# A change to a kernel

A Trainium2 kernel in Tile. Each change is traced through the code before it is run; then its result is given, and at the end why.

## The inputs

From the reference program:

~~~python
D_MODEL = 1024
BATCH = 1
SEQ = 512
DEPTH = 2
GRID_W = 64
HEAD_DIM = 64
NA_HEADS = (D_MODEL // 2) // HEAD_DIM
GQA_Q_HEADS = (D_MODEL // 2) // HEAD_DIM
GQA_KV_HEADS = GQA_Q_HEADS // 4
NA_KH_MAX = 8
NA_KW = 16
ROPE_THETA = 10000.0
Q_BLOCK = 128
NA_WIDTH = NA_HEADS * HEAD_DIM
GQA_WIDTH = GQA_Q_HEADS * HEAD_DIM
KV_WIDTH = GQA_KV_HEADS * HEAD_DIM
MIX_WIDTH = NA_WIDTH + GQA_WIDTH
IN_SPLITS = [NA_WIDTH, NA_WIDTH, NA_WIDTH, GQA_WIDTH, KV_WIDTH, KV_WIDTH]
IN_WIDTH = sum(IN_SPLITS)
IN_SPLIT_POINTS = [int(p) for p in np.cumsum(IN_SPLITS)[:-1]]
MEM_LEN = 256
MEM_HEADS = 4
MEM_HEAD_DIM = 128
MEM_WIDTH = MEM_HEADS * MEM_HEAD_DIM
D_FF = ((8 * D_MODEL // 3 + 127) // 128) * 128
CONV_W = 3
EPS = 1e-6
NEG_INF = -1e30
kernel_name = "hybrid_na_gqa_memxattn_convffn_encoder"
_drawn_inputs = setup_inputs
def setup_inputs(seed: int = 0) -> dict:
    key = jax.random.key(seed)
    ks = jax.random.split(key, 24)
    f32 = jnp.float32
    def normal(k, shape, scale):
        return jax.random.normal(k, shape, f32) * scale
    def gain(k, shape):
        return 1.0 + 0.02 * jax.random.normal(k, shape, f32)
    L = DEPTH
    return {
        "x": normal(ks[0], (BATCH, SEQ, D_MODEL), 1.0),
        "mem": normal(ks[1], (BATCH, MEM_LEN, D_MODEL), 1.0),
        "norm_mix": gain(ks[2], (L, D_MODEL)),
        "w_in": normal(ks[3], (L, D_MODEL, IN_WIDTH), D_MODEL ** -0.5),
        "na_rpb": normal(ks[4], (L, NA_HEADS, 2 * NA_KH_MAX - 1, 2 * NA_KW - 1), 0.1),
        "gqa_q_norm": gain(ks[5], (L, HEAD_DIM)),
        "gqa_k_norm": gain(ks[6], (L, HEAD_DIM)),
        "w_out": normal(ks[7], (L, MIX_WIDTH, D_MODEL), MIX_WIDTH ** -0.5),
        "norm_mem_q": gain(ks[8], (L, D_MODEL)),
        "norm_mem_kv": gain(ks[9], (L, D_MODEL)),
        "w_mem_q": normal(ks[10], (L, D_MODEL, MEM_WIDTH), D_MODEL ** -0.5),
        "w_mem_kv": normal(ks[11], (L, D_MODEL, 2 * MEM_WIDTH), D_MODEL ** -0.5),
        "w_mem_o": normal(ks[12], (L, MEM_WIDTH, D_MODEL), MEM_WIDTH ** -0.5),
        "norm_ffn": gain(ks[13], (L, D_MODEL)),
        "w_up": normal(ks[14], (L, D_MODEL, 2 * D_FF), D_MODEL ** -0.5),
        "conv_w": normal(ks[15], (L, CONV_W, 2 * D_FF), CONV_W ** -0.5),
        "conv_b": normal(ks[16], (L, 2 * D_FF), 0.02),
        "w_down": normal(ks[17], (L, D_FF, D_MODEL), D_FF ** -0.5),
        "norm_final": gain(ks[18], (D_MODEL,)),
    }
def setup_inputs(seed=0):
    import zlib
    import numpy as np
    out = dict(_drawn_inputs(seed))
    spreads = {}
    factors = {'norm_mix': 8.0,
     'na_rpb': 3.788,
     'gqa_q_norm': 8.0,
     'gqa_k_norm': 8.0,
     'norm_mem_q': 8.0,
     'norm_mem_kv': 8.0,
     'conv_b': 2.692,
     'norm_final': 2.91}
    for name, (base, spread) in spreads.items():
        noise = np.random.default_rng([zlib.crc32(name.encode()), seed]).standard_normal(out[name].shape)
        drawn = base * np.exp(spread * noise) if base else spread * noise
        out[name] = __import__('jax').numpy.asarray(drawn.astype(out[name].dtype))
    for name, factor in factors.items():
        out[name] = (out[name] * factor).astype(out[name].dtype)
    return out
~~~

## The kernel

This version passes the check below. Parts that the changes do not touch are left out, as marked.

~~~python
from contextlib import ExitStack
import numpy as np
import concourse.bass as bass
import concourse.tile as tile
from concourse import mybir
from concourse.masks import make_identity
from concourse._compat import with_exitstack
F32 = mybir.dt.float32
F32R = mybir.dt.float32r
AF = mybir.ActivationFunctionType
ALU = mybir.AluOpType
AX = mybir.AxisListType
PSUM = bass.MemoryType.PSUM
DRAM = bass.MemoryType.DRAM
P = 128
S = 512
D = 1024
DEPTH = 2
GW = 64
ROWS = 8
NB = S // P
KC = D // P
HD = 64
MEMN = 256
MB = MEMN // P
D_FF = 2816
NF = D_FF // P
GROUPS = [(0, 8), (8, 7), (15, 7)]
EPS = 1e-6
BIG = 3.0e38
MASKED = -1.0e30
WIN = [0, 64, 192, 256]
WTYPE = [0, 1, 1, 2]
NA_ORDER = [("q", 0), ("k", 0), ("q", 1), ("k", 1), ("v", 0), ("q", 2), ("k", 2), ("v", 1), ("q", 3), ("k", 3)]
G_MIX, G_MQ, G_MKV, G_FFN, CW, CB = 0, 8, 16, 24, 32, 32 + 6 * NF
NPAR = CB + 2 * NF
GQA_ORDER = ["k", 0, 1, "v", 2, 3]
NA_FILL = 2650
GQA_FILL = [3050] * 16 + [4500, 4500, 4500, 6000]
MEM_FILL = [1, 1, 1, 2, 1, 0, 0, 2, 0, 1, 2]
MEM_STEPS = [1, 0, 1, 1, 1, 1, 1, 1, 1] + [0] * 11
N_RAW, N_W, AHEAD, AHEAD_HELD, N_WARM, N_LATE, N_FIRST = 2, 4, 2, 5, 10, 4, 3
class InOrder:
    def __init__(self, tc, engine):
        self.tc, self.engine = tc, engine
    def __getattr__(self, name):
        op = getattr(self.engine, name)
        return lambda *a, **k: self.tc.keep_in_program_order(op(*a, **k))
class Counted(InOrder):
    ns = 0.0
    def matmul(self, out, lhsT, rhs, **k):
        n = 1
        for d in rhs.shape[1:]:
            n *= d
        self.ns += max(107.0, (n + 32) / 2.4)
        return self.tc.keep_in_program_order(self.engine.matmul(out, lhsT, rhs, **k))
class Free:
    def __init__(self, engine):
        self.engine = engine
    def __getattr__(self, name):
        return getattr(self.engine, name)
class PartsView:
    def __init__(self, parts, first):
        self.parts, self.first = parts, first
    def __getitem__(self, i):
        return self.parts[self.first + i]
class Late:
    def __init__(self):
        self.todo, self.ticking = [], False
    def __call__(self, n, fn):
        self.todo.append([n if self.ticking else n + 1, fn])
    def tick(self):
        for e in self.todo:
            e[0] -= 1
        now = [e for e in self.todo if e[0] <= 0]
        self.todo = [e for e in self.todo if e[0] > 0]
        self.ticking = True
        for _, fn in now:
            fn()
        self.ticking = False
    def flush(self):
        while self.todo:
            self.tick()
class Filler:
    def __init__(self, pe, late, *gens):
        self.pe, self.late, self.gens, self.owed, self.gate = pe, late, list(gens), 0.0, None
    def closed(self):
        return not self.gens or self.gate is not None and not self.gate()
    def step(self, n):
        while n > 0 and not self.closed():
            try:
                self.gate = next(self.gens[0])
                n -= 1
            except StopIteration:
                self.gens.pop(0)
            self.late.tick()
    def run(self, ns):
        self.owed += ns
        while self.owed > 0 and not self.closed():
            t = self.pe.ns
            self.step(1)
            self.owed -= self.pe.ns - t
    def finish(self):
        self.step(1 << 30)
        assert not self.gens
        self.late.flush()
def weave(n, steps, filler, quanta):
    last = max(st[0] for st in steps if st)
    for s in range(n + last):
        pieces = iter(quanta(s))
        for st in steps:
            if st is None:
                filler(next(pieces))
            elif 0 <= s - st[0] < n:
                st[1](s - st[0])
@with_exitstack
def encoder_kernel(ctx: ExitStack, tc: tile.TileContext, t: dict, out: bass.AP):
    nc = tc.nc
    PE, SP = Counted(tc, nc.tensor), InOrder(tc, nc.sync)
    late = Late()
    ACT_IN_ORDER = InOrder(tc, nc.scalar)
    ACT, DVE, POOL = Free(nc.scalar), Free(nc.vector), Free(nc.gpsimd)
    cpool = ctx.enter_context(tc.tile_pool(name="cpool", bufs=1))
    xpool = ctx.enter_context(tc.tile_pool(name="xpool", bufs=1))
    wpool = ctx.enter_context(tc.tile_pool(name="wpool", bufs=N_W))
    rpool = ctx.enter_context(tc.tile_pool(name="rpool", bufs=22))
    tpool = ctx.enter_context(tc.tile_pool(name="tpool", bufs=10))
    spool = ctx.enter_context(tc.tile_pool(name="spool", bufs=24))
    psum = ctx.enter_context(tc.tile_pool(name="psum", bufs=2, space=PSUM))
    uid = [0]
    def nm(s):
        uid[0] += 1
        return f"{s}_{uid[0]}"
    def rtile(shape, dt=F32R):
        return rpool.tile([P, *shape], dt, tag="r", name=nm("r"), padded_shape=[P, *pad(shape)])
    def pad(shape):
        n = 1
        for s in shape[1:]:
            n *= s
        return [1024 // n, *shape[1:]]
    def rpair():
        hl = rtile((2, S))
        return hl[:, 0, :], hl[:, 1, :]
    def tmp(shape=(S,)):
        return tpool.tile([P, *shape], F32, tag="t", name=nm("t"))
    def small(n):
        return spool.tile([P, n], F32, tag="s", name=nm("s"), padded_shape=[P, 16])
    def ps(tag, bufs):
        return psum.tile([P, S], F32, tag=tag, name=nm(tag), bufs=bufs)
    ps_mm = lambda: ps("mm", 4)
# ... lines 151 to 153 left out
    plan, raws, ready = [], [], []
    done = [0]
    def emit_raw():
        key, loads, nk, ncol, eng = plan[len(raws)]
        if eng[1:] == "x":
            raw = rtile((nk, ncol), F32)
        else:
            raw = wpool.tile([P, nk, ncol], F32, tag="raw", name=nm("raw"), bufs=N_RAW)
        for dst, src in loads:
            SP.dma_start(dst(raw), src)
        raws.append(raw)
    def emit_split(act=ACT, cuts=2):
# ... lines 166 to 173 left out
        else:
            hi = wpool.tile([P, nk, ncol], F32R, tag="hi", name=nm("hi"))
            lo = wpool.tile([P, nk, ncol], F32R, tag="lo", name=nm("lo"))
        for i in range(cuts):
            k = slice(nk * i // cuts, nk * (i + 1) // cuts)
            act.copy(hi[:, k], raw[:, k])
            (POOL if eng[0] == "P" else DVE).tensor_sub(lo[:, k], raw[:, k], f(hi)[:, k])
        ready.append((hi, lo))
    def get_w(key):
        n = done[0]
        assert plan[n][0] == key, (plan[n][0], key)
        ahead = n + 1 + AHEAD
        while ahead < min(len(plan), n + 1 + AHEAD_HELD) and plan[ahead][4][1:] == "r":
            ahead += 1
        while len(ready) < min(len(plan), ahead):
            while len(raws) < min(len(plan), len(ready) + N_RAW):
                emit_raw()
            emit_split()
        while len(raws) < min(len(plan), len(ready) + N_RAW):
            emit_raw()
        done[0] += 1
        w = ready[n]
        ready[n] = None
        return w
    def cols(key, w, k0, nk, c0, ncol, eng="P"):
        src = w[k0 * P : (k0 + nk) * P, c0 : c0 + ncol].rearrange("(k p) c -> p k c", p=P)
        if plan:
            loads = [(lambda r: r, src)]
        else:
            h = nk // 2
            loads = [(lambda r: r[:, :h], src[:, :h]), (lambda r: r[:, h:], src[:, h:])]
        plan.append((key, loads, nk, ncol, eng))
    def plan_up(l, j):
        cols(("up", j, 0), t["w_up"][l], 0, KC, P * j, P)
        cols(("up", j, 1), t["w_up"][l], 0, KC, D_FF + P * j, P)
    def plan_down(l, g):
        for m in range(KC):
            held = l + 1 == DEPTH and g + 1 == len(GROUPS) and m >= 2
            cols(("down", g, m), t["w_down"][l], *GROUPS[g], P * m, P, "Pr" if held else "P")
    def plan_memv(l, g):
        for kh in range(2):
            cols(("memv", g, kh), t["w_mem_kv"][l], 4 * kh, 4, 512 + 256 * g, 256)
    def plan_layer(l):
        w_in, w_out = t["w_in"][l], t["w_out"][l]
        for n, p in NA_ORDER:
            if n == "v":
                for kh in range(2):
                    cols((n, p, kh), w_in, 4 * kh, 4, 1024 + 256 * p, 256, "DP"[kh])
            else:
                eng = {("q", 0): "D", ("k", 0): "D", ("q", 1): "Dx"}.get((n, p), "P") if l == 0 else "P"
                cols((n, p), w_in, 0, KC, (0 if n == "q" else 512) + P * p, P, eng)
        for n, g in enumerate(GQA_ORDER):
            c = {"k": 2048, "v": 2176}.get(g)
            cols(("g", g), w_in, 0, KC, 1536 + P * g if c is None else c, P)
        for mp in range(4):
            cols(("outn", mp), w_out, 0, 4, 256 * mp, 256, "P")
        for m in range(4):
            cols(("memk", m), t["w_mem_kv"][l], 0, KC, P * m, P)
        for g in range(2):
            plan_memv(l, g)
        for mp in range(4):
            c = slice(256 * mp, 256 * mp + 256)
            plan.append((("outg", 0, mp), [
                (lambda r: r[0:64], w_out[512:768, c].rearrange("(k p) c -> p k c", p=64)),
                (lambda r: r[64:128], w_out[768:1024, c].rearrange("(k p) c -> p k c", p=64)),
            ], 4, 256, "P"))
        for h in range(4):
            cols(("memq", h), t["w_mem_q"][l], 0, KC, P * h, P)
        for mp in range(4):
            cols(("memo", 0, mp), t["w_mem_o"][l], 0, 4, 256 * mp, 256)
        for g, (j0, nj) in enumerate(GROUPS):
            for j in range(j0 + (g > 0), j0 + nj):
                plan_up(l, j)
            if g + 1 < len(GROUPS):
                plan_up(l, j0 + nj)
            plan_down(l, g)
    for l in range(DEPTH):
        plan_layer(l)
    def mm3(ps, ah, al, bh, bl, start, stop):
        PE.matmul(ps, ah, bh, start=start, stop=False)
        PE.matmul(ps, ah, bl, start=False, stop=False)
        PE.matmul(ps, al, bh, start=False, stop=stop)
    def gemm_T(ps, w, ops, ks, first, last, c=slice(0, P)):
        wh, wl = w
        for k in ks:
            mm3(ps, wh[:, k, c], wl[:, k, c], *ops[k], k == first, k == last)
    xT = [xpool.tile([P, S], F32, tag=f"x{c}", name=f"xT{c}") for c in range(KC)]
    par = cpool.tile([P, DEPTH, NPAR], F32, name="par")
    ones = cpool.tile([P, 1], F32, name="ones")
# ... lines 263 to 269 left out
    qkg = cpool.tile([P, DEPTH, 2], F32, name="qkg")
    gfin = cpool.tile([P, KC], F32, name="gfin")
    def load_parameters():
        SP.dma_start(par[:, 0, 8:], t["par"][:, 0, 8:])
        SP.dma_start(par[:, 1], t["par"][:, 1])
        SP.dma_start(qkg, t["qkg"])
        SP.dma_start(gfin, t["gfin"])
    ident = cpool.tile([P, P], F32, name="ident")
    make_identity(nc, ident)
    pairs = cpool.tile([P, 2], F32, name="pairs")
    nc.vector.memset(pairs, 0.0)
    for j in range(2):
        nc.vector.memset(pairs[64 * j : 64 * j + 64, j : j + 1], 1.0)
    mhalf = cpool.tile([P, 16], F32, name="mhalf")
    nc.vector.memset(mhalf, -0.5)
    def rsqrt(src, n, scale):
        v = small(n)
        DVE.tensor_scalar(v, src, scale, EPS, op0=ALU.mult, op1=ALU.add)
        r = small(n)
        POOL.tensor_tensor(r, v, mhalf[:, :n], op=ALU.pow)
        return r
    def row_rep(rstd, n, tag, bufs):
        pr = ps_t()
        for b in range(n):
            PE.matmul(pr[:, b * P : (b + 1) * P], rstd[:, b : b + 1].to_broadcast([P, P]), ident,
                      start=True, stop=True)
        rep = tpool.tile([P, n * P], F32, tag=tag, name=nm(tag), bufs=bufs)
        ACT.copy(rep, pr[:, : n * P])
        return rep
    class Norm:
        def __init__(self, gcol=None, l=None, cols=slice(0, S)):
            self.gcol, self.l, self.acc, self.last, self.cols, self.n = gcol, l, None, None, cols, cols.stop - cols.start
            if gcol is not None:
                self.hi, self.lo = [xpool.tile([P, KC, S], F32R, tag="xg", name=nm("xg"), bufs=2) for _ in range(2)]
                self.ops = [(self.hi[:, c, :], self.lo[:, c, :]) for c in range(KC)]
        def close(self, c, pm):
            DVE.tensor_add(pm, pm, xT[c])
            self.operand(c, src=pm)
            ACT.copy(xT[c], pm)
            self.square(c, src=pm)
        def operand(self, c, act=ACT, src=None):
            src = xT[c] if src is None else src
            g = par[:, self.l, self.gcol + c : self.gcol + c + 1]
            hi, lo = self.ops[c]
            act.activation(hi, src, AF.Copy, scale=g)
            DVE.scalar_tensor_tensor(lo, src, g, f(hi), op0=ALU.mult, op1=ALU.subtract)
        def square(self, c, act=ACT, eng=None, src=None):
            sq = tmp((self.n,))
            act.activation(sq, xT[c][:, self.cols] if src is None else src, AF.Square)
            eng = eng or (POOL if self.gcol is not None and c < KC - 1 else DVE)
            if self.acc is None:
                self.acc = sq
            elif c == KC - 1 and self.gcol is None:
                self.last = sq
            elif c == 1:
                acc = tpool.tile([P, self.n], F32, tag="acc", name=nm("acc"), bufs=1)
                eng.tensor_add(acc, self.acc, sq)
                self.acc = acc
            else:
                eng.tensor_add(self.acc, self.acc, sq)
        def stat(self):
            pv = ps_t()
            nb = self.n // P
            for b in range(nb):
                bs = slice(b * P, b * P + P)
                PE.matmul(pv[:, b : b + 1], self.acc[:, bs], ones, start=True, stop=self.last is None)
                if self.last is not None:
                    PE.matmul(pv[:, b : b + 1], self.last[:, bs], ones, start=False, stop=True)
            self.rstd = rsqrt(pv[:, 0:nb], nb, 1.0 / D)
        def spread(self):
            self.rep = row_rep(self.rstd, self.n // P, "rep", 1)
    def split_psum(hi, lo, ps, scale=None):
        if scale is None:
            ACT.copy(hi, ps)
            DVE.tensor_sub(lo, ps, f(hi))
        else:
            ACT.mul(hi, ps, scale)
            DVE.scalar_tensor_tensor(lo, ps, scale, f(hi), op0=ALU.mult, op1=ALU.subtract)
    def normalise(e, sums, col, eng=DVE):
        eng.tensor_scalar(e, e, sums[:, col : col + 1], 1.0, op0=ALU.mult, op1=ALU.mult)
    def fold(out, po, cs):
        th, o32 = tmp((2, 256)), tmp((256,))
        rows = [slice(64 * j, 64 * j + 64) for j in range(2)]
        for j, r in enumerate(rows):
            ACT.copy(th[r, j], po[64:128, j])
        for j, r in enumerate(rows):
            DVE.tensor_add(o32[r], po[0:64, j], th[r, j])
        ACT.copy(out[0][:, cs], o32)
        POOL.tensor_sub(out[1][:, cs], o32, f(out[0][:, cs]))
    def split_out(o32):
        hi, lo = rpair()
        ACT.copy(hi, o32)
        POOL.tensor_sub(lo, o32, f(hi))
        return hi, lo
    def load_mem():
        raw = [rtile((4, MEMN), F32) for _ in range(2)]
        for i in range(2):
            SP.dma_start(raw[i], t["memT"][i * 512 : (i + 1) * 512, :].rearrange("(k p) n -> p k n", p=P))
        return raw
    mops = []
    def memory_prepare(l, raw=None):
        mops.clear()
        if raw is None:
            raw = load_mem()
            yield
            yield
        for c in range(KC):
            if c % 2 == 0:
# ... lines 378 to 386 left out
    mem_rstd = cpool.tile([P, MB], F32, name="mem_rstd")
    mem_rep = cpool.tile([P, MEMN], F32, name="mem_rep")
# ... lines 389 to 391 left out
        acc = tmp((2, MEMN))
# ... lines 393 to 405 left out
        pr = ps_t()
# ... lines 407 to 414 left out
    nn = Norm(G_MIX, 0)
# ... lines 416 to 421 left out
    for l in range(DEPTH):
# ... lines 423 to 425 left out
        def load_bias(p):
            bias[p] = [rtile((4, 256), F32) for _ in range(2)]
            for j in range(2):
                SP.dma_start(bias[p][j][:, 0:3, :], t["bias"][l, 2 * p + j])
        def project_first():
            w, pms = {}, {}
            for u, k0, k1 in ((0, 0, 2), (1, 0, 2), (0, 2, 4), (1, 2, 4), (2, 0, 4), (0, 4, 6),
                              (1, 4, 6), (2, 4, 6), (0, 6, 8), (1, 6, 8), (2, 6, 8)):
                if u not in w:
                    w[u], pms[u] = get_w(NA_ORDER[u]), ps_mm()
                gemm_T(pms[u], w[u], xg, range(k0, k1), 0, KC - 1)
            load_bias(0)
            load_parameters()
            mix.stat()
            def evict():
                mix.spread()
                for u in range(3):
                    split_qk(*NA_ORDER[u], pms[u])
            late(1, evict)
            yield
        qk, held = {}, []
        def project_qk(n, p):
            w = get_w((n, p))
            pm = ps_mm()
            gemm_T(pm, w, xg, range(0, 4), 0, KC - 1)
            yield
            gemm_T(pm, w, xg, range(4, 8), 0, KC - 1)
            if (n, p) == ("q", 0):
                mix.stat()
                held.append(pm)
            elif (n, p) == ("k", 0):
                mix.spread()
                split_qk("q", 0, held.pop())
                split_qk("k", 0, pm)
            else:
                split_qk(n, p, pm)
            yield
        def split_qk(n, p, pm):
            if n == "q":
                DVE.scalar_tensor_tensor(pm, pm, HD**-0.5, mix.rep, op0=ALU.mult, op1=ALU.mult)
                st = rtile((2, S))
                qk[n, p] = [st[:, j] for j in range(2)]
                split_q(pm, st)
                return
            DVE.tensor_mul(pm, pm, mix.rep)
            kt = [rtile((2, S)) for _ in range(2)]
            qk[n, p] = [kt[j][:, part] for part in range(2) for j in range(2)]
            split_k(pm, kt, (l, p) == (0, 0))
        def split_k(pm, kt, near):
            rows = [(slice(64 * j, 64 * j + 64), slice(64 - 64 * j, 128 - 64 * j)) for j in range(2)]
            for k, (r, o) in zip(kt, rows):
                ACT.copy(k[r, 0], pm[r])
                if near:
                    ACT.copy(k[o, 0], pm[r])
            for k, (r, o) in zip(kt, rows):
                DVE.tensor_sub(k[r, 1], pm[r], f(k[r, 0]))
                if near:
                    DVE.tensor_sub(k[o, 1], pm[r], f(k[r, 0]))
            def double():
                for k, (r, o) in zip(kt, rows):
                    SP.dma_start(f(k[o]), f(k[r]))
            if not near:
                late(1, double)
        def split_q(pm, st):
            halves = [(st[:, j], slice(64 * j, 64 * j + 64), slice(64 - 64 * j, 128 - 64 * j)) for j in range(2)]
            for v, r, o in halves:
                ACT.copy(v[r], pm[r])
            for v, r, o in halves:
                DVE.tensor_sub(v[o], pm[r], f(v[r]))
        vblk = [None, None]
        def project_v(g):
            w = [get_w(("v", g, kh)) for kh in range(2)]
            vs = [rtile((2, 4, P)) for _ in range(4)]
            vblk[g] = {P * b: vs[b // 2][:, b % 2] for b in range(NB)}
            vblk[g].update({P * b + 64: vs[2 + b // 2][:, b % 2] for b in range(NB - 1)})
            for b in range(NB):
                pm = ps_mm()[:, :256]
                bs = slice(b * P, b * P + P)
# ... lines 504 to 506 left out
                v = vblk[g][P * b]
                split_psum(v[:, :, 0:HD], v[:, :, HD:P], pm.rearrange("p (h d) -> p h d", d=HD), mix.rstd[:, b : b + 1])
                if b > 0:
                    o = vblk[g][P * b - 64]
                    ACT.copy(o[0:64], vblk[g][P * b - P][64:128])
                    ACT.copy(o[64:128], v[0:64])
                yield
        na = {}
        parts = [None] * 8
        def na_scores(u):
            p, bp = divmod(u, 2)
            if bp == 0 and p + 1 < 4:
                load_bias(p + 1)
            qst, kst = qk["q", p], qk["k", p]
            sc = [ps_s().rearrange("p (i n) -> p i n", i=2) for _ in range(2)]
            for i in range(2):
                b = 2 * bp + i
                qs, ks = slice(b * P, b * P + P), slice(WIN[b], WIN[b] + 256)
                for j in range(2):
                    for part in range(2):
                        PE.matmul(sc[j][:, i, :], qst[j][:, qs], kst[2 * part + j][:, ks], start=part == 0, stop=part == 1)
            nmx, sums = small(4), small(4)
            es = [tmp((2, 256)) for _ in range(2)]
            for j in range(2):
                for i in range(2):
# ... lines 532 to 542 left out
        def na_normalise(u):
            es, sums = na[u]
            DVE.reciprocal(sums, sums)
            for j in range(2):
                for i in range(2):
                    if i or j:
                        normalise(es[j][:, i, :], sums, 2 * j + i, POOL)
                    else:
                        ACT.activation(es[j][:, i, :], es[j][:, i, :], AF.Copy, scale=sums[:, 2 * j + i : 2 * j + i + 1])
            na[u] = es
        def na_transpose(u):
            es = na[u]
            pts = []
            for j in range(2):
                tr = ps_t()
                for i in range(2):
                    for c in range(2):
                        PE.transpose(tr[:, (2 * i + c) * P : (2 * i + c + 1) * P], es[j][:, i, c * P : (c + 1) * P], ident)
                pt = rtile((2, S))
                split_psum(pt[:, 0, :], pt[:, 1, :], tr)
                pts.append(pt)
            na[u] = pts
        o32s = {}
        def na_values(u):
            p, bp = divmod(u, 2)
            pts = na.pop(u)
            if bp == 0:
                o32s[p] = tmp()
            th, tt = tmp((2, 2, P)), tmp((2, 2, P))
            for j in range(2):
                po = ps_mm().rearrange("p (i n q) -> p i n q", i=2, n=2)
                for i in range(2):
                    b = 2 * bp + i
                    for c in range(2):
                        PE.matmul(po[:, i], vblk[p // 2][WIN[b] + P * c][:, 2 * (p % 2) + j, :],
                                  pts[j][:, :, (2 * i + c) * P : (2 * i + c + 1) * P], start=c == 0, stop=c == 1)
                r = slice(64 * j, 64 * j + 64)
# ... lines 580 to 582 left out
            if bp == 1:
                parts[p] = split_out(o32s.pop(p))
                bias[p] = None
                del qk["q", p], qk["k", p]
# ... lines 587 to 589 left out
        def gqa_tables():
            for i in range(2):
                POOL.tensor_mul(gtab[0][:, i], gtab[0][:, i], mix.rep)
            r2.append(small(NB))
            POOL.tensor_mul(r2[0], mix.rstd, mix.rstd)
        def gqa_project(g):
            w = get_w(("g", g))
            pm = ps_mm()
            for h in range(2):
                gemm_T(pm, w, xg, range(4 * h, 4 * h + 4), 0, KC - 1)
                if h == 0:
                    yield
            if g == "v":
                gqa_v(pm)
            else:
                gqa_rope(g, pm)
            yield
        def gqa_v(pm):
            u = tmp()
            DVE.tensor_mul(u, pm, mix.rep)
            def turn():
                tr = ps_t()
                for b in range(NB):
                    PE.transpose(tr[:, b * P : (b + 1) * P], u[:, b * P : (b + 1) * P], ident)
                gvt.append(rtile((NB, 2, P)))
                split_psum(gvt[0][:, :, :, 0:HD], gvt[0][:, :, :, HD:P], tr.rearrange("p (b h d) -> p b h d", b=NB, h=2))
            late(1, turn)
        def gqa_rope(g, pm):
            gain = qkg[:, l, 0:1] if g != "k" else qkg[:, l, 1:2]
            xs, xr, sq = tmp(), tmp(), tmp()
            ACT.activation(xs, pm, AF.Copy, scale=gain)
            ACT.activation(sq, pm, AF.Square)
            DVE.scalar_tensor_tensor(pm, pm, gain, gtab[0][:, 0], op0=ALU.mult, op1=ALU.mult)
            def rotate():
                for i in range(4):
                    SP.dma_start(xr[32 * i : 32 * i + 32], xs[32 * (i ^ 1) : 32 * (i ^ 1) + 32])
                POOL.tensor_mul(xr, xr, gtab[0][:, 1])
                u = tmp()
                DVE.tensor_add(u, pm, xr)
                pv = ps_t()
                for b in range(NB):
                    PE.matmul(pv[:, 2 * b : 2 * b + 2], sq[:, b * P : (b + 1) * P], pairs, start=True, stop=True)
                v, r = small(2 * NB), small(2 * NB)
                DVE.tensor_tensor(v.rearrange("p (b j) -> p b j", j=2), pv[:, 0 : 2 * NB].rearrange("p (b j) -> p b j", j=2),
                                  r2[0].unsqueeze(2).to_broadcast([P, NB, 2]), op=ALU.mult)
                DVE.tensor_scalar(v, v, *((1.0 / HD, EPS) if g == "k" else (1.0, EPS * HD)), op0=ALU.mult, op1=ALU.add)
                POOL.tensor_tensor(r, v, mhalf[:, : 2 * NB], op=ALU.pow)
                rows = tmp()
                POOL.tensor_copy(rows.rearrange("p (b d) -> p b d", d=HD), r.unsqueeze(2).to_broadcast([P, 2 * NB, HD]))
                late(1, lambda: norm(u, rows))
            def norm(u, rows):
                pr = ps_mm()
                for b in range(NB):
                    PE.matmul(pr[:, b * P : (b + 1) * P], rows[:, b * P : (b + 1) * P], ident, start=True, stop=True)
                DVE.tensor_mul(pr, u, pr)
                if g == "k":
                    gk.extend(rtile((2, S)) for _ in range(2))
                    split_k(pr, gk, False)
                else:
                    gq[g] = rtile((2, S))
                    split_q(pr, gq[g])
            late(1, rotate)
        ga, gpt = {}, {}
        def gqa_scores(u):
            i, b = divmod(u, NB)
            qs = slice(b * P, b * P + P)
            assert gq[i] is not None and gk and gvt
            sc = [ps_s() for _ in range(2)]
            for j in range(2):
                for part in range(2):
                    PE.matmul(sc[j], gq[i][:, j, qs], gk[j][:, part], start=part == 0, stop=part == 1)
            nmx, sums = small(2), small(2)
            es = []
            for j in range(2):
                c = slice(j, j + 1)
                DVE.tensor_reduce(nmx[:, c], sc[j], axis=AX.X, op=ALU.max, negate=True)
                e = tmp()
                ACT.activation(e, sc[j], AF.Exp, bias=nmx[:, c], accum_out=sums[:, c])
                es.append(e)
            ga[u] = es, sums
        def gqa_normalise(u):
            es, sums = ga[u]
            DVE.reciprocal(sums, sums)
            for j in range(2):
                normalise(es[j], sums, j, POOL)
            ga[u] = es
        def gqa_transpose_p(u):
            es = ga.pop(u)
            ib = u % 2
            if ib == 0:
                w = xpool.tile([P, KC, S], F32R, tag="xg", name=nm("xg"), bufs=2)
                w = w.rearrange("p (j n a) q -> p j n (a q)", j=2, n=2)
                gpt[u // 2] = [[w[:, j, n].rearrange("p (b i q) -> p b i q", i=2, q=P) for n in range(2)] for j in range(2)]
            for j in range(2):
                tr = ps_t()
                for k in range(NB):
                    PE.transpose(tr[:, k * P : (k + 1) * P], es[j][:, k * P : (k + 1) * P], ident)
                hi, lo = (v[:, :, ib, :] for v in gpt[u // 2][j])
                split_psum(hi, lo, tr.rearrange("p (k n) -> p k n", n=P))
        gpo, whole = {}, [False] * 4
        def gqa_values(u, j):
            if u % 2 == 0:
# ... lines 692 to 695 left out
            po, pts = gpo[u], gpt[u // 2]
            for k in range(NB):
                for n in range(2):
                    PE.matmul(po[:, j], gvt[0][:, k, j, :], pts[j][n][:, k].rearrange("p i n -> p (i n)"),
                              start=k == 0 and n == 0, stop=k == NB - 1 and n == 1)
            if j == 0:
                return
            del gpo[u], gpt[u // 2]
            if bp == 0:
                parts[4 + i] = rpair()
            fold(parts[4 + i], po, slice(256 * bp, 256 * bp + 256))
            whole[i] = bp == 1
        def out_na():
            for m in range(KC):
                if m % 2 == 0:
                    w = get_w(("outn", m // 2))
                pm = ps_mm()
                c = slice(P * (m % 2), P * (m % 2) + P)
                gemm_T(pm, w, parts[0:4], range(0, 2), 0, 3, c)
                yield
                gemm_T(pm, w, parts[0:4], range(2, 4), 0, 3, c)
                DVE.tensor_add(xT[m], xT[m], pm)
                yield
        def close_rows(name, ops, ready, norm):
            w = [get_w((name, 0, m)) for m in range(2)]
            rows = []
            yield lambda: ready(1)
            for m in range(3):
                rows.append((ps_mm(), w[m // 2], slice(P * (m % 2), P * (m % 2) + P)))
                gemm_T(*rows[m][:2], ops, range(2), 0, 3, rows[m][2])
                yield
            yield lambda: ready(2)
            for pm, ws, c in rows:
                gemm_T(pm, ws, ops, [2], 0, 3, c)
            yield lambda: ready(3)
            norm = norm()
            for m in range(KC):
                if m < 3:
                    pm, ws, c = rows[m]
                    gemm_T(pm, ws, ops, [3], 0, 3, c)
                else:
                    if m >= 4 and m % 2 == 0:
                        w.append(get_w((name, 0, m // 2)))
                    pm = ps_mm()
                    gemm_T(pm, w[m // 2], ops, range(4), 0, 3, slice(P * (m % 2), P * (m % 2) + P))
                norm.close(m, pm)
        memk, memv = [], []
        def memory_keys():
            yield lambda: len(mops) == KC
            for h in range(4):
                if h % 2 == 0:
                    kt = rtile((2, 2, MEMN))
                    memk.extend((kt[:, i, 0, :], kt[:, i, 1, :]) for i in range(2))
                pm = ps_mm()[:, :MEMN]
                gemm_T(pm, get_w(("memk", h)), mops, range(KC), 0, KC - 1)
                u = tmp((MEMN,))
                DVE.tensor_mul(u, pm, mem_rep)
                ACT.copy(memk[h][0], u)
                DVE.tensor_sub(memk[h][1], u, f(memk[h][0]))
                yield
        def memory_values(g):
            if g == 0:
                memv.extend(rpair() for _ in range(MB))
            w = [get_w(("memv", g, kh)) for kh in range(2)]
            for b in range(MB):
                pm = ps_mm()[:, :256]
                bs = slice(b * P, b * P + P)
                for k in range(KC):
                    wh, wl = (v[:, k % 4, :] for v in w[k // 4])
                    mm3(pm, mops[k][0][:, bs], mops[k][1][:, bs], wh, wl, k == 0, k == KC - 1)
                c = slice(256 * g, 256 * g + 256)
                split_psum(memv[b][0][:, c], memv[b][1][:, c], pm, mem_rstd[:, b : b + 1])
                yield
        if l > 0:
            load_bias(0)
        units = [project_v(p) if n == "v" else project_qk(n, p) for n, p in NA_ORDER]
        nns = []
        attn_fill = Filler(
            PE, late, *([project_first(), *units[3:]] if l == 0 else units), *[gqa_project(g) for g in GQA_ORDER],
            out_na(), memory_keys(), memory_values(0), memory_values(1), close_rows("outg", PartsView(parts, 4), lambda k: whole[k], lambda: nns.append(Norm(G_MQ, l)) or nns[0]))
        attn_fill.step(N_FIRST if l == 0 else N_FIRST + 5)
        def na_quanta(s):
            if s == 3:
                gtab.append(rtile((2, S), F32))
                SP.dma_start(gtab[0], t["rope"])
                gqa_tables()
            return [NA_FILL] * 3
        weave(8, [(2, na_transpose), None, (1, na_normalise), (0, na_scores), None, (2, na_values), None], attn_fill.run, na_quanta)
        ms = Filler(PE, late, mem_stat() if l == 0 else memory_prepare(l))
        def gqa_quanta(s):
            ms.step(MEM_STEPS[s])
            return [GQA_FILL[s]]
        weave(4 * NB, [(2, gqa_transpose_p), (1, gqa_normalise), (0, gqa_scores), (3, lambda u: gqa_values(u, 0)),
                       (4, lambda u: gqa_values(u, 1)), None], attn_fill.run, gqa_quanta)
        attn_fill.finish()
        nn = nns[0]
        mq = nn
        mqs, ma, mpt, mo, unscaled = [None] * 4, {}, {}, [None] * 4, []
        def mem_query(h, pm):
            DVE.scalar_tensor_tensor(pm, pm, 128.0**-0.5, mq.rep, op0=ALU.mult, op1=ALU.mult)
            mqs[h] = rpair()
            split_psum(*mqs[h], pm)
        def mem_project(*heads):
            ws, pms = {}, {}
            for ks in (range(0, KC - 2, 2), range(KC - 2, KC, 2)):
                for h in heads:
                    if h not in ws:
                        ws[h], pms[h] = get_w(("memq", h)), ps_mm()
                    for k in ks:
                        gemm_T(pms[h], ws[h], mq.ops, range(k, k + 2), 0, KC - 1)
                        if k + 2 == KC and unscaled is not None:
                            unscaled.append((h, pms[h]))
                        elif k + 2 == KC:
                            mem_query(h, pms[h])
                        yield
        def mem_scores(u):
            h, bp = divmod(u, 2)
            sc = ps_s().rearrange("p (i n) -> p i n", i=2)
            for i in range(2):
                qs = slice((2 * bp + i) * P, (2 * bp + i + 1) * P)
                mm3(sc[:, i, :], *(v[:, qs] for v in mqs[h]), *memk[h], True, True)
            nmx, sums = small(2), small(2)
            DVE.tensor_reduce(nmx, sc, axis=AX.X, op=ALU.max, negate=True)
            e = tmp((2, 256))
            for i in range(2):
                ACT.activation(e[:, i, :], sc[:, i, :], AF.Exp, bias=nmx[:, i : i + 1], accum_out=sums[:, i : i + 1])
            ma[u] = e, sums
        def mem_normalise(u):
            e, sums = ma[u]
            DVE.reciprocal(sums, sums)
            for i in range(2):
                normalise(e[:, i, :], sums, i)
            ma[u] = e
        def mem_transpose(u):
            h, bp = divmod(u, 2)
            e = ma.pop(u)
            if bp == 0:
                mpt[h] = [rtile((2, NB, P)) for _ in range(2)]
            tr = ps_t()
            for i in range(2):
                for c in range(2):
                    PE.transpose(tr[:, (2 * c + i) * P : (2 * c + i + 1) * P], e[:, i, c * P : (c + 1) * P], ident)
            hi, lo = (v[:, :, 2 * bp : 2 * bp + 2, :] for v in mpt[h])
            split_psum(hi, lo, tr.rearrange("p (c i n) -> p c i n", c=2, i=2))
        def mem_values(u):
            h, bp = divmod(u, 2)
            if bp == 0:
                return
            ph, pl = mpt.pop(h)
            po = ps_mm()
            for c in range(2):
                vh, vl = (v[:, h * P : (h + 1) * P] for v in memv[c])
                mm3(po, vh, vl, ph[:, c].rearrange("p b n -> p (b n)"), pl[:, c].rearrange("p b n -> p (b n)"), c == 0, c == 1)
            mo[h] = rpair()
            split_psum(*mo[h], po)
        nn = Norm(G_FFN, l)
        fill = Filler(PE, late, mem_project(0, 1), mem_project(2), mem_project(3), close_rows("memo", mo, lambda k: mo[k] is not None, lambda: nn))
        fill.step(7)
        mq.stat()
        fill.step(2)
        mq.spread()
        for h, pm in unscaled:
            mem_query(h, pm)
        unscaled = None
        fill.step(1)
        weave(8, [(2, mem_transpose), (1, mem_normalise), (0, mem_scores), (3, mem_values), None], fill.step,
              lambda s: [MEM_FILL[s]])
        fill.finish()
        ffn = nn
        acts = {}
        def up_project(j, side):
            pm = ps_mm()
            gemm_T(pm, get_w(("up", j, side)), ffn.ops, range(KC), 0, KC - 1)
            return pm
        def up_first():
            ws, us = [], []
            for side in range(2):
                ws.append(get_w(("up", 0, side)))
                us.append(ps_mm())
                gemm_T(us[side], ws[side], ffn.ops, range(KC - 1), 0, KC - 1)
            for side in range(2):
                gemm_T(us[side], ws[side], ffn.ops, [KC - 1], 0, KC - 1)
                if side == 0:
                    ffn.stat()
            us1 = [up_project(1, 0)]
            ffn.spread()
            up_finish(0, us)
            us1.append(up_project(1, 1))
            up_finish(1, us1)
        def up(j):
            up_finish(j, [up_project(j, side) for side in range(2)])
        def up_finish(j, us):
            for side in range(2):
                u = tmp()
                DVE.tensor_mul(u, us[side], ffn.rep)
                us[side] = u
            cs = []
            for side in range(2):
                ch = side * NF + j
                u = us[side]
                w = [par[:, l, CW + i * 2 * NF + ch : CW + i * 2 * NF + ch + 1] for i in range(3)]
                cc = tmp()
                ACT.activation(cc, u, AF.Identity, bias=par[:, l, CB + ch : CB + ch + 1], scale=w[1])
                for wi, dst, src in (
# ... lines 900 to 933 left out
        def down_last(g):
# ... lines 935 to 937 left out
            def scale(half, m):
                xc = xT[m][:, 256 * half : 256 * half + 256]
                POOL.tensor_scalar(xc, xc, gfin[:, m : m + 1], 1.0, op0=ALU.mult, op1=ALU.mult)
            def finish(norm):
                norm.spread()
                y = [rtile((4, 256), F32) for _ in range(2)]
                for k in range(KC):
                    yk, xk = y[k // 4][:, k % 4], xT[k][:, norm.cols]
                    if k in scaled:
                        POOL.tensor_mul(yk, xk, norm.rep)
                    else:
                        DVE.scalar_tensor_tensor(yk, xk, gfin[:, k : k + 1], norm.rep, op0=ALU.mult, op1=ALU.mult)
                for k in range(0, KC, 2):
                    SP.dma_start(out[k * P : (k + 2) * P, norm.cols].rearrange("(k p) n -> p k n", p=P),
                                 y[k // 4][:, k % 4 : k % 4 + 2])
# ... lines 953 to 991 left out
def _head_order():
    return np.arange(HD).reshape(2, 2, HD // 4).transpose(1, 0, 2).reshape(HD)
def _rope_tables():
    tok = np.arange(S)
    col, row = tok // ROWS, tok % ROWS
    pos = np.stack([row, col], axis=-1).astype(np.float32)
    nf = HD // 4
    inv = np.float32(10000.0) ** (-np.arange(nf, dtype=np.float32) / np.float32(nf))
    ang = (pos[:, :, None] * inv.astype(np.float32)).astype(np.float32)
    c, s = np.cos(ang).reshape(S, 2 * nf).T, np.sin(ang).reshape(S, 2 * nf).T
    tab = np.stack([np.concatenate([c, c, c, c]), np.concatenate([-s, s, -s, s])], axis=1)
    return np.ascontiguousarray(tab.astype(np.float32))
def _in_order():
    order = _head_order()
    heads = [1536 + HD * h for p in range(4) for h in (p, p + 4)] + [2048, 2048 + HD]
    return np.concatenate([np.arange(1536), *[h + order for h in heads], np.arange(2176, 2304)])
def _bias_index():
    q = np.arange(P)
    k = np.arange(256)
    ro = (k % ROWS)[None, :] - (q % ROWS)[:, None] + ROWS - 1
    ci = np.empty((P, 3, 256), np.int64)
    for y, (q0, k0) in enumerate(((0, 0), (16, 8), (48, 32))):
        qc, kc = q0 + q // ROWS, k0 + k // ROWS
        s0 = np.clip(qc - 8, 0, GW - 16)[:, None]
        dc = kc[None, :] - qc[:, None]
        ci[:, y] = np.where((kc >= s0) & (kc < s0 + 16), dc + 15, 31)
    return np.broadcast_to(ro[:, None, :], ci.shape), ci
def kernel(**inputs):
# ... lines 1020 to 1022 left out
    L = DEPTH
    def chunks(v):
        return v.reshape(L, -1, P).transpose(2, 0, 1)
    order = _head_order()
    arrays = {
# ... lines 1028 to 1034 left out
        "qkg": np.stack([np.tile(a[n][:, order], 2).T for n in ("gqa_q_norm", "gqa_k_norm")], axis=2),
# ... lines 1036 to 1044 left out
    t = {n[3:]: nc.dram_tensor(n, v.shape, mybir.dt.from_np(v.dtype), kind="ExternalInput").ap() for n, v in arrays.items()}
    out = nc.dram_tensor("out_0", (D, S), F32, kind="ExternalOutput").ap()
# ... lines 1047 to 1052 left out
~~~

## The check

Each version is built for the chip and then run in the instruction-level simulator with its race detector on. The run must end, and the outputs must be finite and agree with the reference within bounds. A version can fail by a data race, a semaphore race, a deadlock, NaN or inf, wrong values, a read of memory that it has not written, or a refusal by the build. The simulator fills memory that was never written with NaN and refuses most reads of bytes that still belong to an earlier tile. Tile gives a tile its slot at its first write; tiles of one tag take their slots in the order in which the code first writes them, while other ready work may be reordered; a deadlock over slots is found when the kernel is built.

## Change 1, to the kernel above

~~~diff
--- before.py
+++ after.py
@@ -31,15 +31,15 @@
 MASKED = -1.0e30
 WIN = [0, 64, 192, 256]
 WTYPE = [0, 1, 1, 2]
-NA_ORDER = [("q", 0), ("k", 0), ("q", 1), ("k", 1), ("v", 0), ("q", 2), ("k", 2), ("v", 1), ("q", 3), ("k", 3)]
+NA_ORDER = [("q", 0), ("k", 0), ("q", 1), ("k", 1), ("v", 0), ("q", 2), ("k", 2), ("q", 3), ("k", 3), ("v", 1)]
 G_MIX, G_MQ, G_MKV, G_FFN, CW, CB = 0, 8, 16, 24, 32, 32 + 6 * NF
 NPAR = CB + 2 * NF
 GQA_ORDER = ["k", 0, 1, "v", 2, 3]
 NA_FILL = 2650
-GQA_FILL = [3050] * 16 + [4500, 4500, 4500, 6000]
+GQA_FILL = [2950] * 16 + [3000, 3000, 3000, 2900]
 MEM_FILL = [1, 1, 1, 2, 1, 0, 0, 2, 0, 1, 2]
 MEM_STEPS = [1, 0, 1, 1, 1, 1, 1, 1, 1] + [0] * 11
-N_RAW, N_W, AHEAD, AHEAD_HELD, N_WARM, N_LATE, N_FIRST = 2, 4, 2, 5, 10, 4, 3
+N_RAW, N_W, AHEAD, AHEAD_HELD, N_WARM, N_LATE, N_FIRST = 3, 4, 2, 5, 10, 4, 3
 class InOrder:
     def __init__(self, tc, engine):
         self.tc, self.engine = tc, engine
@@ -229,14 +229,15 @@
             cols(("outn", mp), w_out, 0, 4, 256 * mp, 256, "P")
         for m in range(4):
             cols(("memk", m), t["w_mem_kv"][l], 0, KC, P * m, P)
-        for g in range(2):
-            plan_memv(l, g)
+        plan_memv(l, 0)
         for mp in range(4):
             c = slice(256 * mp, 256 * mp + 256)
             plan.append((("outg", 0, mp), [
                 (lambda r: r[0:64], w_out[512:768, c].rearrange("(k p) c -> p k c", p=64)),
                 (lambda r: r[64:128], w_out[768:1024, c].rearrange("(k p) c -> p k c", p=64)),
             ], 4, 256, "P"))
+            if mp == 0:
+                plan_memv(l, 1)
         for h in range(4):
             cols(("memq", h), t["w_mem_q"][l], 0, KC, P * h, P)
         for mp in range(4):
@@ -322,7 +323,7 @@
             elif c == KC - 1 and self.gcol is None:
                 self.last = sq
             elif c == 1:
-                acc = tpool.tile([P, self.n], F32, tag="acc", name=nm("acc"), bufs=1)
+                acc = tmp((self.n,))
                 eng.tensor_add(acc, self.acc, sq)
                 self.acc = acc
             else:
@@ -485,7 +486,7 @@
                 for k, (r, o) in zip(kt, rows):
                     SP.dma_start(f(k[o]), f(k[r]))
             if not near:
-                late(1, double)
+                late(2, double)
         def split_q(pm, st):
             halves = [(st[:, j], slice(64 * j, 64 * j + 64), slice(64 - 64 * j, 128 - 64 * j)) for j in range(2)]
             for v, r, o in halves:
@@ -613,7 +614,7 @@
                     PE.transpose(tr[:, b * P : (b + 1) * P], u[:, b * P : (b + 1) * P], ident)
                 gvt.append(rtile((NB, 2, P)))
                 split_psum(gvt[0][:, :, :, 0:HD], gvt[0][:, :, :, HD:P], tr.rearrange("p (b h d) -> p b h d", b=NB, h=2))
-            late(1, turn)
+            late(2, turn)
         def gqa_rope(g, pm):
             gain = qkg[:, l, 0:1] if g != "k" else qkg[:, l, 1:2]
             xs, xr, sq = tmp(), tmp(), tmp()
@@ -636,7 +637,7 @@
                 POOL.tensor_tensor(r, v, mhalf[:, : 2 * NB], op=ALU.pow)
                 rows = tmp()
                 POOL.tensor_copy(rows.rearrange("p (b d) -> p b d", d=HD), r.unsqueeze(2).to_broadcast([P, 2 * NB, HD]))
-                late(1, lambda: norm(u, rows))
+                late(3, lambda: norm(u, rows))
             def norm(u, rows):
                 pr = ps_mm()
                 for b in range(NB):
@@ -648,7 +649,7 @@
                 else:
                     gq[g] = rtile((2, S))
                     split_q(pr, gq[g])
-            late(1, rotate)
+            late(2, rotate)
         ga, gpt = {}, {}
         def gqa_scores(u):
             i, b = divmod(u, NB)
@@ -716,25 +717,28 @@
                 gemm_T(pm, w, parts[0:4], range(2, 4), 0, 3, c)
                 DVE.tensor_add(xT[m], xT[m], pm)
                 yield
-        def close_rows(name, ops, ready, norm):
-            w = [get_w((name, 0, m)) for m in range(2)]
-            rows = []
+        def close_rows(name, n, ops, ready, norm, *between):
+            w, rows = [], []
             yield lambda: ready(1)
-            for m in range(3):
+            for m in range(n):
+                if m % 2 == 0:
+                    w.append(get_w((name, 0, m // 2)))
                 rows.append((ps_mm(), w[m // 2], slice(P * (m % 2), P * (m % 2) + P)))
                 gemm_T(*rows[m][:2], ops, range(2), 0, 3, rows[m][2])
                 yield
             yield lambda: ready(2)
             for pm, ws, c in rows:
                 gemm_T(pm, ws, ops, [2], 0, 3, c)
+            for gen in between:
+                yield from gen
             yield lambda: ready(3)
             norm = norm()
             for m in range(KC):
-                if m < 3:
+                if m < n:
                     pm, ws, c = rows[m]
                     gemm_T(pm, ws, ops, [3], 0, 3, c)
                 else:
-                    if m >= 4 and m % 2 == 0:
+                    if m // 2 == len(w):
                         w.append(get_w((name, 0, m // 2)))
                     pm = ps_mm()
                     gemm_T(pm, w[m // 2], ops, range(4), 0, 3, slice(P * (m % 2), P * (m % 2) + P))
@@ -772,7 +776,9 @@
         nns = []
         attn_fill = Filler(
             PE, late, *([project_first(), *units[3:]] if l == 0 else units), *[gqa_project(g) for g in GQA_ORDER],
-            out_na(), memory_keys(), memory_values(0), memory_values(1), close_rows("outg", PartsView(parts, 4), lambda k: whole[k], lambda: nns.append(Norm(G_MQ, l)) or nns[0]))
+            out_na(), memory_keys(), memory_values(0),
+            close_rows("outg", 2, PartsView(parts, 4), lambda k: whole[k], lambda: nns.append(Norm(G_MQ, l)) or nns[0],
+                       memory_values(1)))
         attn_fill.step(N_FIRST if l == 0 else N_FIRST + 5)
         def na_quanta(s):
             if s == 3:
@@ -849,7 +855,7 @@
             mo[h] = rpair()
             split_psum(*mo[h], po)
         nn = Norm(G_FFN, l)
-        fill = Filler(PE, late, mem_project(0, 1), mem_project(2), mem_project(3), close_rows("memo", mo, lambda k: mo[k] is not None, lambda: nn))
+        fill = Filler(PE, late, mem_project(0, 1), mem_project(2), mem_project(3), close_rows("memo", 3, mo, lambda k: mo[k] is not None, lambda: nn))
         fill.step(7)
         mq.stat()
         fill.step(2)
~~~

### Trace

1. Hunks, in order.
- `NA_ORDER` moves `("v", 1)` behind `("q", 3)` and `("k", 3)`. `plan_layer` and `units` both follow it.
- `GQA_FILL` is smaller.
- `N_RAW` goes from 2 to 3 (tag `raw`, 4 KiB a slot).
- The plan puts both `memv` 1 loads after `outg` 0.
- `acc` moves from its own one-slot tag to tag `t` (10 slots).
- `double`, `turn` and `rotate` become `late(2, ...)`; `norm` becomes `late(3, ...)`.
- `close_rows` takes `n` and `*between`, and gets its weights later.
- `attn_fill` runs `memory_values(1)` inside `close_rows`; `memo` passes 3.

2. Is the plan order still the `get_w` order? With `n` = 2: m=0 gets outg 0, then `yield from` gets memv 1 kh 0 and kh 1. m=2 has `m // 2 == len(w)` as 1 == 1 and gets outg 1; m=4 and m=6 get outg 2 and 3. With `n` = 3: m=0 and m=2 get two, m=3 has 1 against 2, and m=4 gets the third. The assertion in `get_w` holds.

3. Does space hold? `N_RAW` adds 4096 bytes and the old `acc` returns 2048. Printed pools: xpool 16384 + 32768; wpool 12288 + 32768; rpool 90112; tpool 20480 + 2048 for `rep`; spool 1536. That is 208384. The printed cpool tiles are about 3424 with padding, giving 211808. The Trainium skill's SBUF page leaves about 208 KiB, 212992 bytes. The printed tiles fit by about 1.2 KiB; lines 263 to 269 are left out.

4. Is `vblk[1]` built before `na_values(4)`? A 512-column matmul counts 226.7 ns, so `project_qk` counts 5440. `project_v` should count 4 x 2880 = 11520 (its matmul lines are partly left out). For l=0, `step(3)` ends after `("k", 1)`. From there v0 ends at 11520, q2 at 16960, k2 at 22400, q3 at 27840, k3 at 33280 and v1 at 44800. Each `s` gives 3 x 2650 = 7950. `na_values(4)` stands at s=6 after two fills, at 53000, so v1 exists. Scores 4 and 6 stand at 34450 and 50350, behind k2 and k3 and their `double` calls.

5. Do r tiles overflow with v1 late? Near 42400 in s=5, before `na_scores(5)`: bias 2 and 3 make 4, q2/k2 3, q3/k3 3, v0 4, v1 4, gtab 1, parts[0] 1, pts 2. The total is 22, the pool's size. It closes with none to spare.

6. Are the w slots enough at memv 1? At kh 1, outg 0, kh 0, kh 1 and two entries ahead want 5 of 4 slots. The fifth is outg 2, needed only at m=4. memv 1 and the last outg 0 matmuls need only slots already filled, so PE releases them. This waits but ends.

7. Ticks of the GQA work. A `late(2, ...)` made outside a tick is stored as 3. Each project gives three ticks: y1, y2 and StopIteration. `rotate(k)` thus runs at 0-y1; it stores `norm` as 3, which runs at 1-y1; `double` follows two ticks later. `rotate(0)` runs at 1-y1, `norm(0)` and `rotate(1)` at v-y1, `turn` at 2-y1. The asserts in `gqa_scores` are met: `turn` falls near 71850, before the weave's end at 79500.

8. What do the longer delays hold in tag `t`? `xs` and `sq` live from rope to `rotate`; `u` and `rows` live from `rotate` to `norm`. Between 1-y2 and v-y1, `u`, `rows` of head pair 0 and `xs`, `sq` of pair 1 are all live: 4 tiles. Before the change `rotate` came at StopIteration and `norm` at the next y1, so only `xs`, `sq` remained after y2.

9. Where does that window fall in the NA weave? Each `rotate` and each `norm` counts 4 x 107 = 428. From 44800: k-y2 at 50240, 0-y1 with `rotate(k)` at 53388, 0-y2 at 56108, 1-y1 with `norm(k)` and `rotate(0)` at 59684, 1-y2 at 62404. At s=7 the second fill runs until 58300 + 2650 = 60950. Since 59684 < 60950, 1-y2 is emitted, and the filler then stops. `na_values(5)` comes next, inside the window.

10. Live `t` tiles there: `es` of u=6 and u=7, 4 (transposes 6 and 7 come at s=8 and 9); `o32s[2]`, 1; GQA, 4. That is 9. `th, tt = tmp((2, 2, P)), tmp((2, 2, P))` bring 11 for 10 slots. Before the change the same place had 9 with `th` and `tt`.

11. Can a release come from further on? `u` and `rows` need `norm(0)`; `xs` needs the DMA into `xr`, whose slot comes after `tt` in tag order; `sq` needs `rotate(1)`'s PE matmul; `es` needs `na_transpose(6)`. PE keeps program order: the two `po`, then the v projection, then `norm(0)`. Tag `mm` has 4 banks: `pm` of pair 1 (held until `rotate(1)`), `po` of j=0, `po` of j=1, `pm` of v. `pr` in `norm(0)` is the fifth. `pm` of pair 1 is freed after `pr`.

12. So a `po` must be freed, or v's `pm`. v's `pm` is read by `gqa_v`, behind `norm(0)` on PE through v-y2. The readers of `po` are lines 580 to 582, left out. The printed names `th`, `tt` and `o32s`, beside `fold`, suggest that `po` is consumed through both; then `tt` waits for a slot, `po` waits for `tt`, `pr` waits for `po`, and everything later on PE waits for `pr`. That is a closed cycle. If `po` were freed through `th` alone, it would open.

13. Remaining places. `acc` in tag `t` is not live in this window: `mix.stat()` has read it. In the GQA tail the two held rows, the memv `pm` and one `po` want at most 4 `mm` banks if the left-out `gqa_values` line takes one. Gates: `whole[2]` is set at s=15 and `whole[3]` at s=19, and `finish` runs afterwards.

14. Weighing: data and plan order hold, and space holds narrowly. The strongest fault is the eleventh `t` tile at s=7, with its loop through `mm` and PE order. The forecast is a deadlock over slots found at the build; the uncertainty is in the left-out readers of `po`.

Verdict before the run: it deadlocks (chance of passing: 30 in 100).

### Result

The version deadlocked.

~~~text
DeadlockException: Deadlock detected!
Tile mm_250_1436 (needed by I-1437, InstMatmult from kernel.py::56) is waiting for a slot of tag 'mm' of pool 'psum' (bufs=4); all of that tag's slots are held by mm_223_1304, mm_243_1395, mm_244_1402, mm_249_1423.
Tile t_242_1394 (needed by I-1401, InstTensorTensor from kernel.py::582) is waiting for a slot of tag 't' of pool 'tpool' (bufs=10); all of that tag's slots are held by t_206_1234, t_207_1235, t_208_1244, t_227_1334, t_231_1346, t_236_1365, t_237_1366, t_238_1387, t_240_1389, t_241_1393.
Tile hi_282_1593 (needed by I-1595, InstTensorCopy from kernel.py::179) is waiting for a slot of tag 'hi' of pool 'wpool' (bufs=4); all of that tag's slots are held by hi_193_1177, hi_220_1296, hi_246_1415, hi_262_1501.
If the tiles on a line above must be live at the same time, raise bufs= for their tag or give some of them another tag.
  line 1053, in kernel: with tile.TileContext(nc, schedule_with_timeline_sim=True) as tc:
~~~

## Trying a fix

Steps 9 to 12 found this: `tt` is t_242, with 227 and 231 as pair 0's `u` and `rows`; mm_250 is its `pr`, behind `po` 243 and 244. A repair must emit `norm` before `na_values(5)`; `late(3, ...)` set it off, and 2 would still come after.

~~~diff
--- before.py
+++ after.py
@@ -638,5 +638,5 @@
                 rows = tmp()
                 POOL.tensor_copy(rows.rearrange("p (b d) -> p b d", d=HD), r.unsqueeze(2).to_broadcast([P, 2 * NB, HD]))
-                late(3, lambda: norm(u, rows))
+                late(1, lambda: norm(u, rows))
             def norm(u, rows):
                 pr = ps_mm()
~~~

`norm(0)` now runs in the tick of 1-y2, before `na_values(5)`. Four `es`, `o32s[2]`, `xs`, `sq`, `th` and `tt` make 9 of 10 slots. In `mm`, pair 1's `pm`, `pr` and two `po` fill 4 banks, and `pr` no longer waits behind `po`. `gk` and `gq` take their r tiles earlier, about 18 of 22 by count, and no space is added. The risk left is a later fault in the closing GQA part or layer 1. Chance of passing: 77 in 100.

The patched version passed the check.

The pass confirms that the earlier `norm` opens the loop. It is a cure at build level, and the version was not run on a chip. It gives up the added delay between `rotate` and `norm`, for every head pair. "A repair must emit `norm` before `na_values(5)`" is false: with 2, `norm(0)` comes after it but ahead of v's `pm`, so `pr` is a fourth `mm` tile. That variant was not run.

## Why change 1 failed

A ring of slot waits closes when a tile can be freed only by a callback whose own PSUM tile stands behind tiles that wait for that slot. Both tags have to be full: with a free bank for `pr`, `norm(0)` could run and give `u` and `rows` back even after `th`. The wait for a slot of `hi` is likely a follow-on. Before the change, `norm` ran at the next first yield after its `rotate`, and at this place two GQA tiles fewer were live, so `t` had a slot to spare.

On a chip. The build stops while the instructions are being ordered, so no program exists and nothing reaches a chip.

The trace in hindsight. The forecast was right. Steps 9 to 12 decided it and hold. Step 12 guessed at left-out lines that `po` is consumed through `tt`; the message bears it out, since I-1401, from one of those lines, is an InstTensorTensor that waits for `tt` while both `po` are held; that it reads `po` is inferred, as the line is not printed. Steps 3, 5, 6 and 13 left space, the 22 r tiles, the w slots and the `mm` tail narrow or open; the patched version has the same lines there and gets through, so none of them is a second fault.

To carry over. When a change delays callbacks that hold pool tiles, count the live tiles of each tag at the stage that may run inside the new window, and check whether the callback that frees them now needs a PSUM slot that can come free only after a tile which itself waits for one of those slots.
